# A change to a kernel

A Trainium2 kernel in raw Bass. Each change is traced through the code before it is run; then its result is given, and at the end why.

## The inputs

From the reference program:

~~~python
D_MODEL = 1024
BATCH = 1
SEQ = 512
DEPTH = 2
PLE_DIM = 256
ROPE_THETA = 500000.0
MAX_POS_OFFSET = 4096
A_HEAD_DIM = 64
A_HEADS = D_MODEL // (2 * A_HEAD_DIM)
A_ROT = A_HEAD_DIM // 4
A_PATTERNS = ((128, 1), (512, 4), (2048, 16))
B_HEADS = D_MODEL // 128
B_Q_LORA = 3 * D_MODEL // 8
B_KV_LORA = D_MODEL // 4
B_NOPE = 64
B_ROPE = 32
B_V = 64
C_HEAD_DIM = 64
C_HEADS = D_MODEL // (2 * C_HEAD_DIM)
C_ROT = C_HEAD_DIM // 4
D_FF = 256 * math.ceil(8 * D_MODEL / 3 / 256)
CONV_WIDTH = 3
Q_BLOCK = 128
LN_EPS = 1e-5
RMS_EPS = 1e-6
NEG_INF = -1e30
N_AB = (DEPTH + 1) // 2
N_C = DEPTH // 2
ALPHA = (2 * DEPTH) ** 0.25
BETA = (8 * DEPTH) ** -0.25
A_WIDTH = A_HEADS * A_HEAD_DIM
AB_IN = 3 * A_WIDTH + B_Q_LORA + B_KV_LORA + B_ROPE
AB_MIX = A_WIDTH + B_HEADS * B_V
C_QK = C_HEADS * 2 * C_HEAD_DIM
C_MIX = C_HEADS * 2 * C_HEAD_DIM
N_BRANCH = 4
BRANCH_WIDTH = D_MODEL // N_BRANCH
HEAD_DIM = 64
NSA_HEADS = BRANCH_WIDTH // HEAD_DIM
NSA_CMP_LEN = 32
def setup_inputs(seed=0):
    out = dict(first_inputs(seed))
    for name, value in second_inputs(seed + 1).items():
        if name != "x":
            out[name + "_2"] = value
    return out
def setup_inputs(seed=0):
    import zlib
    import numpy as np
    out = dict(_drawn_inputs(seed))
    spreads = {}
    factors = {'ab_q_norm': 8.0,
     'ab_kv_norm': 8.0,
     'c_subln': 8.0,
     'ffn_conv_b': 7.645,
     'cmp_pos_2': 5.358,
     'cmp_b1_2': 21.996,
     'cmp_b2_2': 8.0}
    for name, (base, spread) in spreads.items():
        noise = np.random.default_rng([zlib.crc32(name.encode()), seed]).standard_normal(out[name].shape)
        drawn = base * np.exp(spread * noise) if base else spread * noise
        out[name] = __import__('jax').numpy.asarray(drawn.astype(out[name].dtype))
    for name, factor in factors.items():
        out[name] = (out[name] * factor).astype(out[name].dtype)
    return out
~~~

## The kernel

This version passes the check below. Parts that the changes do not touch are left out, as marked.

~~~python
import math
from contextlib import ExitStack
import numpy as np
import concourse.bass as bass
from concourse import mybir
F32 = mybir.dt.float32
F32R = mybir.dt.float32r
BF16 = mybir.dt.bfloat16
I32 = mybir.dt.int32
ALU = mybir.AluOpType
ACT = mybir.ActivationFunctionType
AX_X = mybir.AxisListType.X
P = 128
S = 512
# ... lines 15 to 18 left out
HD = 64
# ... lines 20 to 86 left out
for _name, _width in [
    ("ident", P), ("ones", P), ("log_count", ST * S), ("cmp_bias", S), ("tri", P), ("cos2", S), ("sin2", S),
# ... lines 89 to 98 left out
def weight_stream(a):
# ... lines 100 to 105 left out
    for n, key in enumerate(BLOCKS):
        kind, at = key[0], key[1:]
# ... lines 108 to 126 left out
        elif kind == "vC":
            half, i = divmod(at[0], 4)
            put(n, _tile(w_qkv[256 * i:256 * i + 256, 2048 + S * half:2048 + S * half + S]))
# ... lines 130 to 135 left out
        elif kind == "down":
            layer, half, i = at
            put(n, _tile(a["ffn_w_down"][layer][256 * i:256 * i + 256, S * half:S * half + S]))
# ... lines 139 to 150 left out
        else:
            nq, kv, ng, pool, conv, fox, ff, gate, merge = np.split(a["w_in_2"][at[0]], split2[:-1], axis=1)
# ... lines 153 to 165 left out
            elif kind == "fq":
                w = fox[:, P * at[1]:P * at[1] + P]
            elif kind == "fk":
                w = fox[:, 256 + P * at[1]:256 + P * at[1] + P]
            elif kind == "fv":
                w = fox[S * at[1]:S * at[1] + S, 512:768]
# ... lines 172 to 195 left out
    for row in range(4):
# ... lines 197 to 212 left out
        for row, of_q, of_k in ((0, (1, 0, 0), (0, 0, 1)), (1, (0, 1, 0), (0, 0, 1)), (2, (0, 0, 1), (-1, 0, 0)),
                                (3, (0, 0, 1), (0, -1, 0))):
# ... lines 215 to 218 left out
def table_pack():
# ... lines 220 to 222 left out
    put("ident", np.eye(P, dtype=np.float32))
# ... lines 224 to 231 left out
    half = HD // 8
    inv = np.float32(ROPE_THETA) ** (-np.arange(half, dtype=np.float32) / np.float32(half))
    full = np.zeros(P, np.float32)
    for lo in (0, HD):
        full[lo:lo + 2 * half] = np.concatenate([-inv, inv])
# ... lines 237 to 258 left out
            made[64 * (g % 2):64 * (g % 2) + 64, l, 192 + 64 * (g // 2):256 + 64 * (g // 2)] = a["pool_w_2"][l, g]
    return made.reshape(P, -1)
def host_layout(a):
    cmp_pos = a["cmp_pos_2"].transpose(1, 3, 0, 2).reshape(P, DEPTH * CMP_LEN)
    b2v = np.broadcast_to(a["cmp_b2_2"][:, 1].reshape(1, -1), (P, DEPTH * HD))
    c = np.ascontiguousarray
    return {
        "weights": weight_stream(a),
        "x_t": c(_tile(c(a["x"][0].T))),
        "p_t": c(np.concatenate([_tile(c(a["p"][l, 0].T)) for l in range(DEPTH)], 1)),
        "positions": c(np.broadcast_to(a["positions"], (P, S))),
        "columns": column_pack(a),
        "tables": table_pack(),
        "small_w": small_weights(a),
        "cmp_pos": c(cmp_pos),
        "b2v": c(b2v),
        "lam": c(np.broadcast_to(a["c_lambda"].reshape(1, -1), (P, 4 * HD))),
    }
def attention_units():
    units = [("A", j) for j in range(A_HEADS // 2)] + [("B", j) for j in range(B_HEADS // 2)]
    units += [("C", h) for h in range(C_HEADS)]
    for layer in range(DEPTH):
        units += [(kind, layer, j) for j in range(2) for kind in ("slc", "win")]
        units += [("fox", layer, j) for j in range(2)]
    return units
def group_of(u):
    return ("nsa",) + u[1:] if u[0] in ("slc", "win") else u
UNITS = attention_units()
TURNS = [(u, i) for u in UNITS for i in range(ST)]
TURN_AT = {key: n for n, key in enumerate(TURNS)}
GROUPS = list(dict.fromkeys(group_of(u) for u in UNITS))
GROUP_AT = {u: GROUPS.index(group_of(u)) for u in UNITS}
def rope_jobs():
    jobs = [("kpe",)] + [("qkA", t) for t in range(8)] + [("qB", r) for r in range(2)]
    jobs += [("qkC", t) for t in C_ORDER]
    for layer in range(DEPTH):
        jobs += [(kind, layer) for kind in ("kskw", "nq0", "nq1", "kc")]
    return jobs
ROPES = rope_jobs()
ROPE_AT = {key: n for n, key in enumerate(ROPES)}
N_INPUTS, N_LATER = 5, 4
N_CLEAR = 7
SETUP = {"rest": 8, "lam_sums": 10, "all": 13}
_c2 = round((2 * math.pi - 6.28125) * 2 ** 21) / 2 ** 21
SWAP_A = [(i + 8) % 16 if i < 16 else i for i in range(32)]
SWAP_B = [(i + 16) % 32 for i in range(32)]
TWO_PI = (6.28125, _c2, 2 * math.pi - 6.28125 - _c2)
X_PIECES = ((0, 1), (1, 2), (2, 4), (4, 6), (6, 8))
WARM = 4
EARLY = 4
CENTRED = (1, 3, 1, 3)
EARLY_RMS = (7, 7, 7)
AHEAD = 2
CONV_BANK = (0, 1, 2, 3, 0, 2)
PLE_BANK, GATE_BANK = (4, 6, 0, 1), (5, 7, 2, 3)
SQUARES_ODD = 6
C_AHEAD = 5
C_LATER = C_ORDER[C_AHEAD:]
C_SINGLE = 2 * len(C_LATER) + 2
SECOND_UPPER = ("ks", "kw", "fq0", "nq0", "fq1", "nq1", "fk0", "fk1")
FIRST_P_BANK = (0, 2, 1, 3)
ROUNDED = 7
GATE_ORDER = (2, 3, 4, 5, 0, 1, 6, 7)
def build(nc, dram, out):
    ctx = ExitStack()
    with ctx:
        def sb(name, shape, dt=F32):
            return ctx.enter_context(nc.sbuf_tensor(name, shape, dt))
        def sem(name):
            return ctx.enter_context(nc.semaphore(name))
        REGION = 134
        ring = sb("ring", [P, RING, BLK])
        w_both = sb("w_both", [P, 2, RING, BLK], F32R)
        w_parts = [w_both[:, 0], w_both[:, 1]]
        x = sb("x", [P, KD, S])
        region_at = nc.sbuf_base
        region = sb("region", [P, REGION * KB])
        cols = sb("cols", [P, NCOLS])
        tabs = sb("tabs", [P, TABS["log_count"]])
        rope_at = nc.sbuf_base
        rope_a = sb("rope_a", [P, 2, S])
        small_w = sb("small_w", [P, DEPTH * 320])
        cmp_pos = sb("cmp_pos", [P, DEPTH * CMP_LEN])
        b2v = sb("b2v", [P, DEPTH * HD])
        prob_at = nc.sbuf_base
        work = sb("work", [P, 6, S])
        prob, rope_tmp = work[:, 0:4, :], work[:, 4:6, :]
        std_at = nc.sbuf_base
        std = sb("std", [P, 2, S])
        rstd = sb("rstd", [P, 2, S])
        early_sum = rope_tmp[:, 0, :]
        unit = sb("unit", [P, 1])
        table_in = sb("table_in", [P, 2])
        negmax = sb("negmax", [P, 8])
        rowsum = sb("rowsum", [P, 8])
        rownorm = sb("rownorm", [P, 8])
        inverse_tmp = sb("inverse_tmp", [P, S // 32])
        drift_16, var_16, std_16 = (sb(name, [P, S // 32]) for name in ("drift_16", "var_16", "std_16"))
        cmp_negmax = sb("cmp_negmax", [P, 16])
        neg_lam = sb("neg_lam", [P, 8])
        ident_bf = sb("ident_bf", [P, P], BF16)
        tri_bf = sb("tri_bf", [P, P], BF16)
        cmp_bias_bf = sb("cmp_bias_bf", [P, S], BF16)
        banks = ctx.enter_context(nc.psum_tensor("bank", [P, 8, S], F32))
        psum = [banks[:, i, :] for i in range(8)]
        def place(kb, *shape):
            at, n = int(kb * KB), int(np.prod(shape))
            assert at + n <= REGION * KB
            v = region[:, at:at + n]
            if len(shape) == 2:
                return v.rearrange("p (a b) -> p a b", a=shape[0])
            if len(shape) == 3:
                return v.rearrange("p (a b c) -> p a b c", a=shape[0], b=shape[1])
            if len(shape) == 4:
                return v.rearrange("p (a b c d) -> p a b c d", a=shape[0], b=shape[1], c=shape[2])
            return v
        def parts(name, kb, *shape, base=region_at):
            size = 4 * int(np.prod(shape))
            return [nc.alloc_sbuf_tensor_at(f"{name}_{part}", [P, *shape], F32R, offset=base + int(1024 * kb) + i * size)
                    for i, part in enumerate(("hi", "lo"))]
        def parts_at(name, kbs, *shape):
            return [nc.alloc_sbuf_tensor_at(f"{name}_{part}", [P, *shape], F32R, offset=region_at + 1024 * kb)
                    for kb, part in zip(kbs, ("hi", "lo"))]
        def col(name, i=0, rows=slice(0, P)):
            return cols[rows, COLS[name] + i:COLS[name] + i + 1]
        LATE_KB = REGION - (NTABS - TABS["cos2"]) / KB
        late = place(LATE_KB, NTABS - TABS["cos2"])
        def tab(name, width):
            if TABS[name] >= TABS["cos2"]:
                return late[:, TABS[name] - TABS["cos2"]:TABS[name] - TABS["cos2"] + width]
            return tabs[:, TABS[name]:TABS[name] + width]
        ident, ones = tab("ident", P), tab("ones", P)
        inv_count = tab("inv_count", 2 * S).rearrange("p (t s) -> p t s", t=2)
        moving = parts("moving", 0, KD, S)
        moving_c = parts("moving_c", 32, KD, S)
        z = place(32, KD, S)
        pt = [place(16, ST, S), place(24, ST, S)]
        pt_half = place(32, 2, 2, ST * 2 * P).rearrange("p h c (t q) -> p h c t q", t=ST)
        mix = place(48, KD, S)
        pos_raw, pos_f = mix[:, 0, :].bitcast(I32), mix[:, 1, :]
        lam_in = mix[:, 2, 0:4 * HD]
        masks_in = place(48 + 6, S + P)
        angle, rest = z[:, 0:2, :], z[:, 4:6, :]
        turns, half_sines, clipped = banks[:, 4:6, :], banks[:, 4:6, :], banks[:, 6:8, :]
# ... lines 403 to 442 left out
        decay_k, decay_q0 = parts("decay", 92, S)
# ... lines 444 to 505 left out
        constants_bf = sem("constants_bf")
# ... lines 507 to 559 left out
        for layer in range(DEPTH):
# ... lines 561 to 564 left out
            for key in ["kcvc", "small", "kskw", "vsvw", "blocks", "vc", "cmp_shift", "cmp_p", "decay", "cmp_pt", "pooled",
# ... lines 566 to 587 left out
        TOKENS = [slice(0, S // 2), slice(S // 2, S)]
# ... lines 589 to 600 left out
        def _(sp):
# ... lines 602 to 615 left out
            sp.dma_start(masks_in, dram["tables"][:, lo + ST * S:lo + ST * S + S + P]).then_inc(inputs_in, 16)
# ... lines 617 to 629 left out
        def _(pe):
# ... lines 631 to 719 left out
            def scores(u, i, q, k, extra, causal=False, in_parts=None):
# ... lines 721 to 734 left out
                for more in extra(u):
# ... lines 736 to 739 left out
            def heads_in_pairs(units, q, k, v, extra, causal=False, seed=None, between=None, last_rope=None,
# ... lines 741 to 743 left out
                def values(u, h, tiles):
                    g = GROUP_AT[u]
                    opens = not seed or u[0] == "fox"
# ... lines 747 to 766 left out
                for u, i in turns[:AHEAD]:
                    if second and i == 1:
                        second()
                    scores(u, i, q, k, extra, causal, in_parts)
# ... lines 771 to 776 left out
                def turn(u, i):
# ... lines 778 to 780 left out
                    for c in range(2):
                        pe.wait_ge(scaled, 2 * t + c + 1)
                        for kt in range(i + 1 if causal else ST):
                            mm = pe.transpose(psum[4 + c][:, kt * P:kt * P + P],
                                              prob_slot(u, t, c)[:, kt * P:kt * P + P], ident)
                    mm.then_inc(turned, 1)
                for first in range(0, len(turns), together):
                    group = range(first, first + together)
                    for n in group:
                        if n + AHEAD < len(turns):
                            scores(*turns[n + AHEAD], q, k, extra, causal, in_parts)
# ... lines 792 to 801 left out
            def sum_heads(g):
                if g:
                    pe.wait_ge(attended, GROUP_AT[("C", C_HEADS - 2)] + 1)
                for n in range(4 * g, 4 * g + 4):
                    rows = slice(32 * (n % 4), 32 * (n % 4) + 32)
# ... lines 807 to 809 left out
            def spread_heads(g):
# ... lines 811 to 813 left out
                for n in range(4 * g, 4 * g + 4):
                    rows = slice(32 * (n % 4), 32 * (n % 4) + 32)
                    if g:
                        pe.wait_ge(normed, T["normed"][("C", n - 4)])
                    pe.matmul(spread_bank(n), ident[rows, rows.start:rows.start + 1].broadcast_to([32, P]), rstd[rows, g, :],
                              start=True, stop=True).then_inc(c_spread, 1)
            def heads_blended(units, q, k, v, rhs, in_parts):
# ... lines 821 to 862 left out
                for n, (u, i) in enumerate(turns):
# ... lines 864 to 875 left out
                    for kt in range(ST):
                        mm = pe.transpose(c_turned_bank(n)[:, kt * P:kt * P + P], blend_slot(t, 0)[:, kt * P:kt * P + P], ident)
# ... lines 878 to 884 left out
                last_values(units[-1], 0, 2, slice(0, S - P))
                spread_heads(0)
                last_values(units[-1], 2, ST, slice(0, S - P))
                last_values(units[-1], 0, ST, slice(S - P, S))
# ... lines 889 to 929 left out
            def feed_forward(i):
# ... lines 931 to 936 left out
                def gate_and_up(it, par):
                    pe.wait_ge(hid_ready, 2 * it + (par + 1 + KF * layer))
                    for half in range(2):
                        b = n0 + 2 * par + half
                        half_of(4 * it + b, 0)
                        w = both(w_parts, np.s_[:, b % RING, :])
                        for k in range(KD):
# ... lines 944 to 946 left out
                            mm = passes(psum[2 * half + par][:], cols_of(w, k * P, P), moved(k), k == 0, k == KD - 1)
# ... lines 948 to 991 left out
            def project_p(layer, half):
                key = ("pleproj", layer, half)
# ... lines 994 to 1047 left out
            def mixer_b():
                pe.wait_ge(parts_ready, T["parts"][("lat", 4)])
                for i in range(3):
                    w = arrived(("qup", i))
                    for c in range(2):
                        n = 2 * i + c
                        if n >= 4:
                            pe.wait_ge(attended, GROUP_AT[("A", n - 2)] + 1)
                        for k in range(3):
                            if 3 * c + k == 4:
                                mm.then_inc(half_done, 1)
                                arrived(("qup", i), 1)
                            mm = passes(psum[n if n < 4 else n + 2][:], cols_of(w, (3 * c + k) * P, P), moved(k), k == 0, k == 2)
                    mm.then_inc(block_done, 1)
                w = arrived(("kvk", 0))
                for j in range(4):
                    if j == 2:
                        mm.then_inc(half_done, 1)
                        arrived(("kvk", 0), 1)
                    if j < 2:
                        pe.wait_ge(rope_freed, ROPE_AT[("qB", j)] + 1)
                    else:
                        pe.wait_ge(qb_stored, 2 * j - 2)
                    for k in range(2):
                        lo = j * 2 * P + k * P
                        mm = passes(psum[j][:], cols_of(w, lo, P), moved(3 + k), k == 0, k == 1)
                mm.then_inc(block_done, 1)
                pe.wait_ge(roped, ROPE_AT[("qB", 1)] + 1)
                pe.wait_ge(qb_stored, 8)
                values_b(0)
                values_b(1).then_inc(first_values, 1)
            def values_b(st):
                for k in range(2):
                    w = arrived(("kvv", 0), k)
                    mm = passes(psum[4 + st][:], cols_of(moved(3 + k), st * P, P), cols_of(w, k * S, S), k == 0, k == 1)
                    if (st, k) == (3, 0):
                        mm.then_inc(half_done, 1)
                return mm
            def heads_ab(kind):
                if kind == "A":
                    pe.wait_ge(v_stored, T["v"][("A", 3)])
                    pe.wait_ge(roped, ROPE_AT[("qkA", 5)] + 1)
                    pe.wait_ge(constants_bf, 3)
                else:
                    pe.wait_ge(kb_stored, 4)
                    pe.wait_ge(kpe_spread, B_HEADS // 2)
                half = lambda c: slice(HD * c, HD * c + HD)
                def q(u, c):
                    return qk_a[half(c), u[1], :] if u[0] == "A" else q_b[0:B_QK, 2 * u[1] + c, :]
                def k(u, c):
                    return qk_a[half(c), 4 + u[1], :] if u[0] == "A" else k_b[0:B_QK, 2 * u[1] + c, :]
                def v(u, t, c):
                    lo = HD * (2 * u[1] + c)
                    return v_ab[:, t, lo:lo + HD]
                def opened():
                    if kind == "A":
                        project_half(("qkA", 7), psum[7][:], moved, 0)
                    else:
                        values_b(3).then_inc(block_done, 1)
                        pe.wait_ge(v_stored, T["v"][("B", 1)])
                def before_second():
                    values_b(2)
                    pe.wait_ge(kb_stored, B_HEADS)
                def values_stored(n):
                    if n == 1:
                        pe.wait_ge(v_stored, T["v"][("B", 3)])
                def last_keys(n):
                    if n == 0:
                        project_half(("qkA", 7), psum[7][:], moved, 1)
                    elif n == 5:
                        pe.wait_ge(roped, ROPE_AT[("qkA", 7)] + 1)
                heads_in_pairs([u for u in UNITS if u[0] == kind], q, k, v, lambda u: [],
                               last_rope=("qkA", 6) if kind == "A" else None, opened=opened,
                               second=before_second if kind == "B" else None,
                               between=last_keys if kind == "A" else values_stored)
            def mixer_c():
                moved_c = lambda k: both(moving_c, np.s_[:, k, :])
                for half in range(2):
                    pe.wait_ge(x_ple, KD if half else KD - 2)
                    tokens_values([("vC", 4 * half + i) for i in range(4)], moved_c,
                                  [psum[4 * (1 - half) + i][:] for i in range(4)], S, 2, ready=("x", 1))
                for n, bank in enumerate((6, 7, 6)):
                    if n < 2:
                        pe.wait_ge(v_stored, T["v"][("C", n + 2)])
                    else:
                        pe.wait_ge(rope_freed, ROPE_AT[("qkC", C_ORDER[n - 2])] + 1)
                    project(("qkC", C_ORDER[n]), psum[bank][:], moved_c)
            def heads_c():
                half = lambda c: slice(HD * c, HD * c + HD)
                def parts_c(u, i):
                    return [[(c_upper[half(c), c_slot(t), :], c_lower[half(c), c_slot(t), :]) for t in (u[1], 8 + u[1])]
# ... lines 1139 to 1161 left out
            def turn_hidden(layer):
# ... lines 1163 to 1165 left out
                pe.matmul(turned, upper, ident[:, 0:2 * CMP_N], start=True, stop=False, skip_group_check=True)
                pe.matmul(turned, upper, ident[:, 2 * CMP_N:4 * CMP_N], start=False, stop=False, skip_group_check=True)
                pe.matmul(turned, lower, ident[:, 0:2 * CMP_N], start=False, stop=True,
                          skip_group_check=True).then_inc(hid_turned, 1)
            def tokens_first(layer):
                pe.wait_ge(stored, T["stored"][("gsig", layer)])
                for i in range(ST):
                    mm = pe.transpose(psum[6][:, i * P:i * P + P], gate_sig[:, i * P:i * P + P], ident)
                mm.then_inc(spread, 1)
                pe.wait_ge(prepared, T["prepared"][("vsvw", layer)])
                for i in range(ST):
                    mm = pe.transpose(psum[7][:, i * P:i * P + P], v_t[:, i * P:i * P + P], ident)
                mm.then_inc(spread, 1)
            def compressed_scores(layer):
# ... lines 1180 to 1182 left out
                for odd in range(2):
                    pe.matmul(psum[6 + odd][:, 0:2 * P], ident_bf[:], mask, start=True, stop=True)
                for i in range(ST):
                    for j in range(2):
                        lo = (2 * i + j) * CMP_N
                        for odd in range(2):
                            rows = slice(HD * odd, HD * odd + HD)
# ... lines 1190 to 1192 left out
            def compressed_transposes(layer):
                pe.wait_ge(prepared, T["prepared"][("cmp_p", layer)])
                for i in range(ST):
                    mm = pe.transpose(psum[7][:, i * P:i * P + P], cmp_p[:, i * P:i * P + P], ident)
                mm.then_inc(compress_step, 1)
            def project_second(layer):
# ... lines 1199 to 1238 left out
                project(("pool", layer, 1), psum[1][:], rhs)
                pe.wait_ge(prepared, T["prepared"][("vc", layer)])
                compressed_scores(layer)
                stored_at("pool1")
                pe.wait_ge(second_split, T["second"][("fk1", layer)])
                tokens_values([("fv", layer, i) for i in range(2)], rhs, [psum[i][:, 0:256] for i in range(4)], 256, 4)
                compressed_transposes(layer)
                def pool_products():
                    prepared_at("pooled")
                    for g in range(4):
                        rows = slice(HD * (g % 2), HD * (g % 2) + HD)
                        at = lo + 192 + HD * (g // 2)
                        pe.matmul(psum[4 + g][rows, :], small_w[rows, at:at + HD], mix[rows, 2 + g // 2, :], start=True,
                                  stop=True).then_inc(spread, 1)
                for t, before in enumerate(("fv0", "fv1", "fv2", "fv3", "cx0", "cb0")):
                    stored_at(before)
                    project(("conv", layer, t), psum[CONV_BANK[t]][:], rhs, halfway=pool_products if t == 5 else None)
            def heads_second(layer):
                half = lambda c: slice(HD * c, HD * c + HD)
                pe.wait_ge(stored, T["stored"][("cb1", layer)])
                pe.wait_ge(prepared, T["prepared"][("cu0", layer)])
                pe.wait_ge(cleared, N_CLEAR * (layer + 1))
                pe.wait_ge(prepared, T["prepared"][("cmp_pt", layer)])
                def seed(u):
                    pe.matmul(out_bank(u), vc_bd[:, u[2], :], cmp_pt, start=True, stop=True, skip_group_check=True)
                def gate_third(n):
                    if n == len(turns) - 1:
                        return
                    t, part = divmod(n + 1, 3)
                    if part == 0 and t:
                        pe.wait_ge(stored, T["stored"][(f"sr{t - 1}", layer)])
                    project_third(("sgate", layer, t), psum[7][:], part)
                def parts_second(u, i):
                    names = (f"fq{u[2]}", f"fk{u[2]}") if u[0] == "fox" else (f"nq{u[2]}", "kw" if u[0] == "win" else "ks")
                    return [[[part[half(c), :] for part in second_parts[name]] for name in names] for c in range(2)]
                def v(u, t, c):
                    if u[0] == "fox":
                        lo = HD * (2 * u[2] + c)
                        return v_f[:, t, lo:lo + HD]
# ... lines 1278 to 1287 stand in the diff
                    pe.wait_ge(prepared, T["prepared"][("cu1", layer)])
                heads_in_pairs([u for u in UNITS if len(u) == 3 and u[1] == layer], None, None, v, extra, in_parts=parts_second, causal=True, seed=seed,
                               between=gate_third, second=before_second, together=2)
            def merge(layer):
                n0 = AT[("merge", layer, 0, 0)]
                per = N_BRANCH + 1
                with pe.Fori(0, KD // 4) as it:
                    for d in range(4):
                        for i in range(N_BRANCH):
                            b = n0 + per * d + i
                            half_of(4 * per * it + b, 0)
                            pe.wait_ge(sig_ready, 16 * it + (4 * d + i + 1 + 32 * layer))
                            w = both(w_parts, np.s_[:, b % RING, :])
                            for k in range(KD):
                                if k == KD // 2:
                                    mm.then_inc(half_done, 1)
                                    half_of(4 * per * it + b, 1)
                                mm = passes(psum[i][:], cols_of(w, k * P, P), moved(k), k == 0, k == KD - 1)
                            mm.then_inc(block_done, 1)
                        b = n0 + per * d + N_BRANCH
                        half_of(4 * per * it + b, 0)
                        pe.wait_ge(merged, 4 * it + (d + 2 + KD * layer))
                        pe.wait_ge(parts_ready, T["parts"][("branch", layer, GATE_ORDER[-1])])
                        w = both(w_parts, np.s_[:, b % RING, :])
                        for i in range(N_BRANCH):
                            if i == 2:
                                mm.then_inc(half_done, 1)
                                half_of(4 * per * it + b, 1)
                            for k in range(2):
                                j = 2 * i + k
                                mm = passes(psum[4 + i][:], cols_of(w, j * P, P), both(branch, np.s_[:, j, :]), k == 0, k == 1)
                        mm.then_inc(block_done, 1)
                pe.wait_ge(sig_ready, N_BRANCH + 32 * (layer + 1))
                def out_part(n, tiles):
                    key = ("out2", layer, n)
                    w = arrived(key)
                    for k in tiles:
                        if k == KD // 2:
                            mm.then_inc(half_done, 1)
# ... lines 1327 to 1376 left out
        def _(act):
# ... lines 1378 to 1452 left out
                deviation(("C", 0), c_sums[0], P, col("eps_ln"), 0)
                for at in turns[-2:]:
                    copy_turned(*at)
                finish(units[-2])
                split_mix(1, range(2))
                finish(units[-1])
                split_mix(1, range(2, 4))
                deviation(("C", 1), c_sums[1], P, col("eps_ln"), 1)
                split_mix(1, range(4, C_HEADS))
            def load_p(layer):
                act.dma_start(p_in_t, dram["p_t"][:, layer * 2 * S:layer * 2 * S + 2 * S].rearrange(
                    "p (t s) -> p t s", t=2)).then_inc(p_loaded, 16)
            def setup():
                load_x(act, 0)
                load_x(act, 1)
                def first_block_upper(s, h):
                    at = slice(h * BLK // 2, (h + 1) * BLK // 2)
                    act.wait_ge(first_in if (s, h) == (0, 0) else full[s], 16)
                    act.activation(w_parts[0][:, s, at], ring[:, s, at], ACT.Copy).then_inc(first_upper, 1)
                for n in range(KD):
                    if n in (0, 2, 4, 6):
                        first_block_upper(n // 4, n // 2 % 2)
                    act.wait_ge(x_in[min(n, n // 2 + 1)], 16)
                    upper(("x", 0, n), moving[0][:, n, :], x[:, n, :])
                act.nop().then_inc(sig_ready, N_BRANCH)
                values(range(4), ("vA", 3), lambda i: v_ab[:, i, :], lambda i: psum[i])
                lo = TABS["log_count"]
                act.dma_start(log_count, dram["tables"][:, lo:lo + ST * S].rearrange("p (q k) -> p q k", q=ST)).then_inc(
                    later_in, 16)
                act.dma_start(small_w[:, :], dram["small_w"]).then_inc(later_in, 16)
                act.dma_start(cmp_pos[:, :], dram["cmp_pos"]).then_inc(later_in, 16)
                act.dma_start(b2v[:, :], dram["b2v"]).then_inc(later_in, 16)
                load_p(0)
                act.wait_ge(setup_dve, SETUP["rest"])
                act.activation(sin_a, clipped[:, 0, :], ACT.Sin)
                act.activation(sin_b, clipped[:, 1, :], ACT.Sin)
                act.activation(half_sines, clipped, ACT.Sin, scale=0.5).then_inc(sines_half, 1)
                act.wait_ge(sines_half, 1)
                act.activation(half_sines, half_sines, ACT.Square).then_inc(setup_act, 1)
                act.wait_ge(setup_dve, SETUP["lam_sums"])
                act.activation(neg_lam[:, 2:4], neg_lam[:, 0:2], ACT.Exp).then_inc(setup_act, 1)
            def mixer_a():
                act.wait_ge(constants_bf, 3)
                for n in range(5):
                    act.wait_ge(block_done, done(("lat", n)))
                    act.activation(lat[:, n, :], psum[n % 4][:], ACT.Copy).then_inc(lat_raw, 1)
                    act.wait_ge(lat_raw, n + 1)
                    act.activation(lat_square[:, n, :], lat[:, n, :], ACT.Square).then_inc(squared, 1)
                deviation(("lat", 0), psum[6], Q_LORA, col("eps_rms"), 0)
                deviation(("lat", 1), psum[7], KV_LORA, col("eps_rms"), 1)
            def mixer_b():
                for h in range(B_HEADS):
                    act.wait_ge(block_done, done(("qup", 1 + h // 4)))
                    bank = psum[2 + h // 2 if h < 4 else 4 + h // 2]
                    act.activation(q_b[0:B_NOPE, h, :], bank[HD * (h % 2):HD * (h % 2) + HD, :], ACT.Copy,
                                   scale=B_QK ** -0.5).then_inc(qb_stored, 1)
                act.wait_ge(block_done, done(("kvk", 0)))
                for h in range(B_HEADS):
                    act.activation(k_b[0:B_NOPE, h, :], psum[h // 2][HD * (h % 2):HD * (h % 2) + HD, :],
                                   ACT.Copy).then_inc(kb_stored, 1)
            def split_mix(layer, tiles):
                for n in tiles:
                    act.wait_ge(normed, T["normed"][("C", n)])
                    upper(("mix", layer, n), moving[0][:, n, :], mix_c[:, n, :] if n < 4 else spread_bank(n))
            def scaled_ahead(i):
                tiles = z_ffn if i % 2 else z
                act.wait_ge(block_done, done(("down", i // 2, 0, 0) if i % 2 else ("mixout", i // 2, 0)))
                if i % 2:
                    act.wait_ge(x_joined, i // 2 + 1)
                for n in range(direct(i), KD):
                    act.activation(tiles[:, n, :], x[:, n, :], ACT.Copy, scale=ALPHA).then_inc(prescaled, 1)
            def keep_first_p(layer, n):
                if n < 3:
                    act.wait_ge(p_projected, 3 * layer + n + 1)
                else:
                    act.wait_ge(block_done, done(("pleproj", layer, 0)))
                act.activation(first_p[n], psum[FIRST_P_BANK[n]][:], ACT.Copy).then_inc(p_kept, 1)
            def norm_squares(i):
                src = z_ffn if i % 2 else z
                if i % 2 == 0:
                    act.wait_ge(p_loaded, 16 * (i // 2 + 1))
                    act.wait_ge(parts_ready, T["parts"][("mix", i // 2, KD - 1)])
                    upper(("p", i // 2), p_parts[0][:, :, :], p_in_t)
                scaled_ahead(i)
                through_bank = range(1, 4 if i % 2 else KD - 1)
# ... lines 1538 to 1615 left out
            def mixer_c():
                for half in range(2):
                    act.wait_ge(block_done, done(("vC", 4 * half + 3)))
                    for st in range(ST):
                        act.activation(v_c[:, st, S * half:S * half + S], psum[4 * (1 - half) + st][:],
# ... lines 1621 to 1656 left out
            def zero_blocks(c):
                rows = slice(HD * c, HD * c + HD)
# ... lines 1659 to 1663 left out
            def project_second(layer):
# ... lines 1665 to 1674 left out
                for c in range(2):
                    rows = slice(HD * c, HD * c + HD)
# ... lines 1677 to 1726 left out
                for g in range(4):
                    act.wait_ge(spread, 6 * layer + g + 3)
                    rows = slice(HD * (g % 2), HD * (g % 2) + HD)
                    store(mix[rows, 2 + g // 2, :], psum[4 + g][rows, :],
                          scale=col("pool_scale", 2 * layer + g // 2, rows))
            def upper_weights(layer, i):
                n = AT[("w1", layer, 0)] + i
                act.wait_ge(full[n % RING], 16 * (n // RING) + 16)
                for h, spent in enumerate((half_done, block_done)):
                    at = slice(h * BLK // 2, (h + 1) * BLK // 2)
# ... lines 1737 to 1773 left out
        def _(dve):
# ... lines 1775 to 1792 left out
            def rope_second(job, tile, sin, scale=1.0, outs=None, late_bank=None):
# ... lines 1794 to 1796 left out
                for out, at in outs or [(tile, slice(0, rows))]:
# ... lines 1798 to 1807 left out
            def normalize(key, tiles, gains, buf, behind=None, first=None, bank=None):
                dve.wait_ge(std_ready, T["std"][key])
                inverse(rstd[:, buf, :], std[:, buf, :], slice(0, P))
# ... lines 1811 to 1861 left out
                normalised(*turns[-1])
                finish(units[-1])
                for _, step in pending:
                    step()
            def setup():
                dve.nop().then_inc(hid_ready, 2)
                dve.nop().then_inc(merged, 2)
                for n in range(KD):
                    lower(("x", 0, n), both(moving, np.s_[:, n, :]), x[:, n, :])
                dve.wait_ge(inputs_in, 16 * N_INPUTS)
                n = [0]
                def step(ins):
                    n[0] += 1
                    ins.then_inc(setup_dve, 1)
                    dve.wait_ge(setup_dve, n[0])
                step(dve.tensor_copy(pos_f, pos_raw))
                for j, name in ((0, "inv_a"), (1, "inv_b")):
                    dve.tensor_scalar(angle[:, j, :], pos_f, col(name), None, ALU.mult)
                step(dve.memset(std[:, 0, 0:1], 0.0))
                step(dve.tensor_scalar(turns, angle[:, :, :], 1.0 / (2 * math.pi), 12582912.0, ALU.mult, ALU.add))
                step(dve.tensor_scalar(turns, turns, -12582912.0, None, ALU.add))
                step(dve.scalar_tensor_tensor(out=rest[:, :, :], in0=turns, scalar=-TWO_PI[0],
                                              in1=angle[:, :, :], op0=ALU.mult, op1=ALU.add))
                for part in TWO_PI[1:]:
                    step(dve.scalar_tensor_tensor(out=rest[:, :, :], in0=turns, scalar=-part,
                                                  in1=rest[:, :, :], op0=ALU.mult, op1=ALU.add))
                step(dve.tensor_scalar(clipped, rest[:, :, :], 3.1415925, -3.1415925, ALU.min, ALU.max))
                assert n[0] == SETUP["rest"], n
                dve.tensor_tensor(lam_in[:, 0:HD], lam_in[:, 0:HD], lam_in[:, HD:2 * HD], ALU.mult)
                step(dve.tensor_tensor(lam_in[:, 2 * HD:3 * HD], lam_in[:, 2 * HD:3 * HD], lam_in[:, 3 * HD:4 * HD], ALU.mult))
                step(dve.tensor_reduce(neg_lam[:, 0:2], lam_in.rearrange("p (a b) -> p a b", a=2)[:, :, 0:HD], AX_X, ALU.add))
                assert n[0] == SETUP["lam_sums"], n
                dve.wait_ge(setup_act, 1)
                dve.tensor_scalar(cos_a, half_sines[:, 0, :], -2.0, 1.0, ALU.mult, ALU.add)
                step(dve.tensor_scalar(cos_b, half_sines[:, 1, :], -2.0, 1.0, ALU.mult, ALU.add))
                dve.wait_ge(setup_act, 2)
                step(dve.tensor_tensor(neg_lam[:, 4:5], neg_lam[:, 3:4], neg_lam[:, 2:3], ALU.subtract))
                link(dve.tensor_scalar(neg_lam[:, 5:6], neg_lam[:, 4:5], -LAMBDA_INIT, None, ALU.add))
                dve.memset(neg_lam[:, 4:5], 1.0)
                dve.tensor_scalar(neg_lam[:, 6:7], col("subln"), 1.0 - LAMBDA_INIT, None, ALU.mult)
                dve.tensor_copy(ident_bf[:], ident).then_inc(constants_bf, 1)
                dve.tensor_copy(tri_bf[:], masks_in[:, S:S + P]).then_inc(constants_bf, 1)
                dve.tensor_copy(cmp_bias_bf[:], masks_in[:, 0:S]).then_inc(constants_bf, 1)
                dve.wait_ge(constants_bf, 3)
            def mixer_a():
                dve.wait_ge(block_done, done(("kpe", 0)))
                rope_first(("kpe",), psum[1][0:B_QK, :], kpe[0:B_QK, :], cos_b[0:B_QK, :], SWAP_B)
                rope_second(("kpe",), kpe[0:B_QK, :], sin_b[0:B_QK, :])
                steps = latent_norms()
                for t in range(7):
                    scale = HD ** -0.5 if t < 4 else 1.0
                    dve.wait_ge(block_done, done(("qkA", t)))
                    rope_first(("qkA", t), psum[t % 4][:], qk_a[:, t, :], cos_a, SWAP_A, scale)
                    if t < 6:
                        rope_second(("qkA", t), qk_a[:, t, :], sin_a, scale)
                        steps[t]()
            def mixer_b():
                dve.wait_ge(block_done, done(("qup", 0)))
                for r in range(2):
                    rope_first(("qB", r), psum[r][:], q_rope[:, r, :], cos_b, SWAP_B, B_QK ** -0.5)
                for r in range(2):
                    outs = [(q_b[B_NOPE:B_QK, 4 * r + c, :], slice(B_ROPE * c, B_ROPE * c + B_ROPE)) for c in range(4)]
                    rope_second(("qB", r), q_rope[:, r, :], sin_b, B_QK ** -0.5, outs)
            def latent_norms():
                steps = []
                for j, (name, lo, hi) in enumerate((("q_norm", 0, 3), ("kv_norm", 3, 5))):
                    def invert(j=j):
                        dve.wait_ge(std_ready, T["std"][("lat", j)])
                        inverse(rstd[:, j, :], std[:, j, :], slice(0, P))
                    steps.append(invert)
                    for n in range(lo, hi):
                        def scale(n=n, j=j, gain=col(name, n - lo)):
                            dve.scalar_tensor_tensor(out=lat[:, n, :], in0=lat[:, n, :], scalar=gain,
                                                     in1=rstd[:, j, :], op0=ALU.mult, op1=ALU.mult).then_inc(normed, 1)
                        steps.append(scale)
                return steps
            def split_here(key, n, src):
                dve.tensor_copy(moving[0][:, n, :], src).then_inc(hi_ready, 1)
                lower(key, both(moving, np.s_[:, n, :]), src)
            def mixed_steps():
                def split(n):
                    dve.wait_ge(block_done, done(("qup", 2) if n < 3 else ("kvv", 0)))
                    dve.wait_ge(attended, GROUP_AT[("A" if n < 4 else "B", n % 4)] + 1)
                    split_here(("mix", 0, n), n, mix[:, n, :])
                return [(2 if n < 4 else ST * (n - 3) + 4, lambda n=n: split(n)) for n in range(KD)]
            def latent_steps():
# ... lines 1948 to 2116 left out
            def per_layer(layer):
                for n in range(KD):
                    dve.wait_ge(ple_sig, KD * layer + n + 1)
                    dve.wait_ge(block_done, done(("pleproj", layer, 1)))
                    if n < 4:
                        dve.wait_ge(p_kept, 4 * layer + n + 1)
                        bank, other = psum[GATE_BANK[n]][:], first_p[n]
                    else:
                        bank, other = psum[PLE_BANK[n % 4]][:], sig_p[:, n, :]
                    dve.tensor_tensor(bank, other, bank, ALU.mult).then_inc(ple_term, 1)
# ... lines 2127 to 2301 left out
            def project_second(layer):
# ... lines 2303 to 2322 left out
                for c in range(2):
                    rows = slice(HD * c, HD * c + HD)
# ... lines 2325 to 2337 left out
                def lower_keys(key, c):
# ... lines 2339 to 2341 left out
                    for rows in (slice(0, HD), slice(HD, P)):
# ... lines 2343 to 2369 left out
                for h in range(4):
                    rows = slice(32 * h, 32 * h + 32)
# ... lines 2372 to 2415 left out
                def mean(src, g):
                    rows = slice(HD * (g % 2), HD * (g % 2) + HD)
# ... lines 2418 to 2450 left out
            def heads_second(layer):
# ... lines 2452 to 2455 left out
                attention([u for u in UNITS if len(u) == 3 and u[1] == layer],
                          lambda u: mix[:, (6 if u[0] == "fox" else 0) + u[2], :], causal=True, gate=gate,
                          first=[(3, step) for step in convolution_steps(layer)])
            def merge(layer):
                for t in GATE_ORDER:
                    if t in (0, 1, 6, 7):
                        dve.wait_ge(attended, GROUP_AT[("win" if t < 2 else "fox", layer, t % 2)] + 1)
# ... lines 2463 to 2508 left out
        def _(pool):
            pool.memset(unit[:, :], 1.0).then_inc(unit_set, 1)
            pool.wait_ge(unit_set, 1)
            def split(s, n, used=None, between=None):
                pool.wait_ge(full[s], 16 * (n // RING) + 16 if isinstance(n, int) else used[0])
                for h, spent in enumerate((half_done, block_done)):
                    at = slice(h * BLK // 2, (h + 1) * BLK // 2)
# ... lines 2516 to 2533 left out
            def split_half(n, h):
                s, at = n % RING, slice(h * BLK // 2, (h + 1) * BLK // 2)
# ... lines 2536 to 2556 left out
            def split_first_p(layer):
                n = AT[("pleproj", layer, 0)]
                pool.wait_ge(full[n % RING], 16 * (n // RING) + 16)
                for h in range(2):
                    at = slice(h * BLK // 2, (h + 1) * BLK // 2)
# ... lines 2562 to 2576 left out
            def split_rounded(n):
                layer, s = BLOCKS[n][1], n % RING
                for h in range(2):
                    at = slice(h * BLK // 2, (h + 1) * BLK // 2)
# ... lines 2581 to 2593 left out
            for s in range(RING):
                for h in range(2):
                    at = slice(h * BLK // 2, (h + 1) * BLK // 2)
# ... lines 2597 to 2638 left out
~~~

## The check

Each version is built for the chip and then run in the instruction-level simulator with its race detector on. The run must end, and the outputs must be finite and agree with the reference within bounds. A version can fail by a data race, a semaphore race, a deadlock, NaN or inf, wrong values, a read of memory that it has not written, or a refusal by the build. The simulator fills memory that was never written with NaN and refuses most reads of bytes that still belong to an earlier tile.

## Change 1, to the kernel above

~~~diff
--- before.py
+++ after.py
@@ -1278,10 +1278,14 @@
                     return (v_s if u[0] == "slc" else v_w)[:, t, :]
                 def decay(bank, u, c, i):
                     return bank, (decay_q0, decay_q1)[u[2]][half(c), i * P:i * P + P], decay_k[half(c), 0:i * P + P]
-                def diagonal(bank, u, c, i):
-                    return bank[:, i * P:i * P + P], ident_bf[:], tri_bf[:]
+                def diagonal_of(other):
+                    def diagonal(bank, u, c, i):
+                        rows = half(c ^ other)
+                        return bank[:, i * P:i * P + P], ident_bf[rows, :], tri_bf[rows, :]
+                    return diagonal
+                diagonal = [diagonal_of(0), diagonal_of(1)]
                 turns = [(u, i) for u in UNITS if len(u) == 3 and u[1] == layer for i in range(ST)]
-                extra = lambda u: [decay, diagonal] if u[0] == "fox" else [diagonal]
+                extra = lambda u: [decay, *diagonal] if u[0] == "fox" else diagonal
                 def before_second():
                     pe.wait_ge(stored, T["stored"][("pm3", layer)])
                     gate_third(-1)
~~~

### Trace

1. Hunk 1: `diagonal` becomes `diagonal_of(other)`, with `rows = half(c ^ other)`. The operands are now `ident_bf[rows, :]` and `tri_bf[rows, :]`, each [64, 128] bf16 in SBUF. The output is unchanged: `bank[:, i * P:i * P + P]`, [128, 128] fp32 in PSUM. `diagonal` is then a list of two functions.
`extra` returns `[decay, *diagonal]` for fox and `diagonal` otherwise, so each score bank gets two mask matmuls of K=64 in place of one of K=128. No semaphore, wait or allocation changes.

2. Names. `diagonal_of` has an inner `diagonal` local to itself, and the outer `diagonal` is bound once to the list. `extra` reads the list when called. `other` is bound per call as 0 or 1. No late-binding fault arises.

3. Indices, with `half = lambda c: slice(HD * c, HD * c + HD)`. For c=0: other=0 gives rows 0:64, other=1 gives rows 64:128. For c=1: other=0 gives 64:128, other=1 gives 0:64. Each bank receives both halves once. Columns: i=0 gives 0:128, i=2 gives 256:384, i=3 gives 384:512. All lie inside one bank of 512 fp32.

4. Values. A matmul computes `lhsT.T @ rhs`. `ident_bf[0:64, :].T @ tri_bf[0:64, :]` yields tri rows 0:64 on output partitions 0:64 and zeros on 64:128. The other half yields the complement. Their sum is `tri`, the old term. Does adding change rounding? Each output element gets its tri value from one matmul and exact zeros from the other, so no, provided both accumulate. The loop body under `for more in extra(u):` is left out, and its start and stop flags cannot be read. Fox already passed a two-item list, so the loop takes more than one term per bank.

5. Legality. Stationary and moving operand both start at partition 0 or both at 64, and the output starts at PSUM partition 0 with M=128. The Trainium skill, TensorE: Matmul & The Clock Gate, states that the row tile position follows the operands' start partition, at 0/32/64/96. Both 0 and 64 qualify, and bf16 with N=128 is within limits. No refusal shows in the operands.

6. Who writes the bytes read? `dve.tensor_copy(ident_bf[:], ident)` and `dve.tensor_copy(tri_bf[:], masks_in[:, S:S + P])` write all 128 partitions, each with `.then_inc(constants_bf, 1)`. PE runs `pe.wait_ge(constants_bf, 3)` in `heads_ab("A")`, and A units come first in `attention_units`. The new reads are subsets of those bytes, so nothing unwritten is read.

7. Neighbours on PE. By step 5, the other=0 matmul sits in row tile `64*c` and the other=1 matmul in row tile `64*(c^1)`. Both come from the same `bank` argument and write the same columns on all 128 partitions, so all four quadrants of that bank. Before the change the mask matmul spanned rows 0:128, the whole array. The `decay` term and `parts_second` use `half(c)` only, so each bank saw one 64-row tile plus the full array. Now a bank sees two disjoint row tiles.

8. Can the two overlap? The same TensorE page states that matmuls in distinct row groups run concurrently, a few ns apart at the start, though they start and end in program order. The Trainium skill, PSUM — Partial Sum Buffer, states that different row tiles may not access one bank at the same time, that software must synchronise them, and that two such writes of one tiling mode into one bank and quadrant raise the collision error at four or more fp32 columns. Here there are 128 columns. Program order alone therefore does not keep them apart.

9. Does a line separate them? The diff adds no wait and no increment. The two functions are adjacent in the list. The lines around the `extra` loop are left out, including whether a loop over c nests inside it. With c outside, the pair for one bank is back to back. With c inside, the order is (c0, rows 0:64), (c1, rows 64:128), (c0, rows 64:128), (c1, rows 0:64). In that order bank c1 gets rows 64:128 and, two instructions later, rows 0:64, still with no printed completion wait. The printed `compressed_scores` sends its two row halves to `psum[6 + odd]`, separate banks; the new code does not.

10. Semaphores. The increment after the scores is in the left-out lines. The diff holds no `then_inc`, and no printed count depends on the length of `extra(u)`, so no deadlock or semaphore race follows from the printed lines.

11. Weighing. Values, bounds and operand rules close in steps 3 to 6. What stays open is two TensorE writes from row tiles 0 and 64 into one bank with nothing between them. It first arises at the first turn of `heads_second(0)`, unit `("slc", 0, 0)`, i=0, columns 0:128. The forecast is a PSUM bank conflict, reported as a data race. The remaining doubt is the unseen loop body, and whether the build refuses the pair earlier.

Verdict before the run: it fails with a data race (chance of passing: 17 in 100).

### Result

The version failed with a data race.

~~~text
PsumBankConflict: PSUM bank conflict (core 0): PE WRITE(bank) and the earlier PE WRITE(bank) both use PSUM bank 0, partitions 0-31, and nothing orders them: the earlier instruction is PE instruction #6605 and engine PE is only synchronized with PE instructions through #6570. PSUM collision: two Tensor Engine matmuls from different row tiles (stationary operands at SBUF partitions 0 and 64, tiling mode 64x128) write the same PSUM bank quadrant (partitions 0-127 and 0-127) without ordering. The PE array runs different row tiles of one tiling mode concurrently; on trn2 this is NRT error 1004 (PSUM_COLLISION) at 4 or more fp32 columns per matmul and silently wrong sums at 1-2 columns.
Prior Instruction I-6095 :  PE Matmult out=[dt.float32@bank_set:[[4096, 128], [1, 128]]] in=[dt.bfloat16@tri_bf_set:[[128, 64], [1, 128]], dt.bfloat16@ident_bf_set:[[128, 64], [1, 128]]] start_tensor_calc=False stop_tensor_calc=True tile_size=(64, 128) tile_position=(0, 0) 
Current Instruction I-6097 :  PE Matmult out=[dt.float32@bank_set:[[4096, 128], [1, 128]]] in=[dt.bfloat16@tri_bf_set+8192:[[128, 64], [1, 128]], dt.bfloat16@ident_bf_set+8192:[[128, 64], [1, 128]]] start_tensor_calc=False stop_tensor_calc=True tile_size=(64, 128) tile_position=(64, 0) 
~~~

## Trying a fix

Steps 7, 8 and 11 found this: I-6095 and I-6097 are one bank's `diagonal` halves, stationary partitions 0 and 64, both in bank 0. A repair needs a completion wait between them, for either `c`; the first half must share the scores' row tile, `half(c)`.

~~~diff
--- before.py
+++ after.py
@@ -505,4 +505,6 @@
         c_inverse, c_spread = sem("c_inverse"), sem("c_spread")
         constants_bf = sem("constants_bf")
+        mask_halves = sem("mask_halves")
+        mask_halves_issued = [0]
         stored, prepared, spread = sem("stored"), sem("prepared"), sem("spread")
         hid_turned = sem("hid_turned")
@@ -1279,12 +1281,13 @@
                 def decay(bank, u, c, i):
                     return bank, (decay_q0, decay_q1)[u[2]][half(c), i * P:i * P + P], decay_k[half(c), 0:i * P + P]
-                def diagonal_of(other):
-                    def diagonal(bank, u, c, i):
-                        rows = half(c ^ other)
-                        return bank[:, i * P:i * P + P], ident_bf[rows, :], tri_bf[rows, :]
-                    return diagonal
-                diagonal = [diagonal_of(0), diagonal_of(1)]
+                def diagonal(bank, u, c, i):
+                    masked = bank[:, i * P:i * P + P]
+                    pe.matmul(masked, ident_bf[half(c), :], tri_bf[half(c), :], start=False, stop=True,
+                              skip_group_check=True).then_inc(mask_halves, 1)
+                    mask_halves_issued[0] += 1
+                    pe.wait_ge(mask_halves, mask_halves_issued[0])
+                    return masked, ident_bf[half(1 - c), :], tri_bf[half(1 - c), :]
                 turns = [(u, i) for u in UNITS if len(u) == 3 and u[1] == layer for i in range(ST)]
-                extra = lambda u: [decay, *diagonal] if u[0] == "fox" else diagonal
+                extra = lambda u: [decay, diagonal] if u[0] == "fox" else [diagonal]
                 def before_second():
                     pe.wait_ge(stored, T["stored"][("pm3", layer)])
~~~

The first half stays in row tile `half(c)` and increments `mask_halves` on completion; PE waits for that count before the returned half enters the other row tile. Both K=64 products remain. The count runs on over both layers, to 96, and only PE touches it, so no deadlock should follow. The main risk is that the left-out loop likely, but not certainly, calls `diagonal` once per bank, just before issuing its result; one more semaphore is a small risk. Chance of passing: 86 in 100.

The patched version passed the check.

The pass confirms that the wait orders both banks' halves and that the values still agree. The patch cures the fault and keeps two K=64 products; it was not run on a chip. The wait also holds later PE work, such as the other bank's mask. "must share" holds for one wait; a second wait would allow either order. Nor is a wait the only repair, as "needs" has it: operands laid out so that both halves stay in row tile `half(c)` would need none. The forecast guessed, and said so, how the left-out loop calls `diagonal`.

## Why change 1 failed

The Trainium skill, PSUM — Partial Sum Buffer, gives the rule: two TensorE writes from different row tiles of one tiling mode into one bank and quadrant need ordering by software. Before the change the mask matmul used all 128 rows, and the printed 64-row terms of a bank used only `half(c)`, so no bank met two 64-row tiles unordered. A chip would be harmed: at 4 or more fp32 columns the collision raises error 1004.

The trace in hindsight. Steps 7 and 8 decided it, and they hold.

Steps 4, 9 and 10 rested on the left-out body of `for more in extra(u):`. The message settles part of this: both matmuls carry `start_tensor_calc=False`, nothing orders them, and the build accepted the operands. The ids lie two apart, which likely matches step 9's order with c inside. The message does not name the unit, so step 11's `("slc", 0, 0)`, i=0 is likely but unconfirmed.

The failing run stopped at the conflict, so step 4's sum was not checked there; the patched version, which adds the same two halves, passed. Step 9's remark that `compressed_scores` sends its row halves to `psum[6 + odd]` is not shown by the printed code: the printed matmul into `psum[6 + odd]` uses all of `ident_bf[:]`, and the lines that use `rows` are left out.

To carry over. When a matmul is split along K into row tiles, list the operand start partition of every matmul that writes each PSUM bank. Two different row tiles of one tiling mode must not write one bank quadrant at the same time, and queue order does not ensure that: order them by completion, give them different banks, or relocate the operands to the same row tile.
